# A change to a kernel

A Trainium2 kernel in Tile. Each change is traced through the code before it is run; then its result is given, and at the end why.

## The inputs

From the reference program:

~~~python
D_MODEL = 1024
BATCH = 1
SEQ = 512
DEPTH = 2
GRID_W = 64
CTX_LEN = 256
N_MIXERS = 2
GLA_HEADS = 4
GLA_DK = D_MODEL // 2
GLA_DV = D_MODEL
GLA_DK_HEAD = GLA_DK // GLA_HEADS
GLA_DV_HEAD = GLA_DV // GLA_HEADS
GLA_LOW_RANK = 16
GLA_GATE_NORM = 16.0
GLA_CHUNK = 64
ROPE_BASE = 10000.0
NA_HEADS = 16
NA_HEAD_DIM = D_MODEL // NA_HEADS
NA_KH = 8
NA_KW = 16
D_FF = 2816
CONV_W = 3
EPS = 1e-6
BLOCK = 128
MLA_HEADS = 8
MLA_NOPE = 64
MLA_ROPE = 32
MLA_V = 64
MLA_Q_RANK = 384
MLA_KV_RANK = 256
SB_HEADS = 8
SB_DIM = 64
RET_HEADS = 8
RET_DK = 64
RET_DV = 64
BRANCH_WIDTH = 512
N_BRANCH = 3
D_FF_2 = 4 * D_MODEL
IN_SIZES = (MLA_Q_RANK, MLA_KV_RANK, MLA_ROPE,
            SB_HEADS * SB_DIM, SB_HEADS * SB_DIM, SB_HEADS * SB_DIM,
            RET_HEADS * RET_DK, RET_HEADS * RET_DK, RET_HEADS * RET_DV, RET_HEADS * RET_DV,
            N_BRANCH * D_MODEL)
D_IN = sum(IN_SIZES)
_drawn_inputs = setup_inputs
def setup_inputs(seed=0):
    out = dict(first_inputs(seed))
    for name, value in second_inputs(seed + 1).items():
        if name != "x":
            out[name + "_2"] = value
    return out
def setup_inputs(seed=0):
    import zlib
    import numpy as np
    out = dict(_drawn_inputs(seed))
    spreads = {}
    factors = {'norm1_g': 4.853,
     'norm2_g': 4.669,
     'ffn_conv_b': 7.171,
     'gla_a_b': 4.37,
     'gla_norm_g': 8.0,
     'na_rpb': 8.0,
     'norm_mix_g_2': 2.799,
     'mla_q_norm_g_2': 8.0,
     'mla_kv_norm_g_2': 8.0,
     'ret_norm_g_2': 6.805,
     'final_norm_g_2': 8.12,
     'norm_mlp_g_2': 5.118}
    for name, (base, spread) in spreads.items():
        noise = np.random.default_rng([zlib.crc32(name.encode()), seed]).standard_normal(out[name].shape)
        drawn = base * np.exp(spread * noise) if base else spread * noise
        out[name] = __import__('jax').numpy.asarray(drawn.astype(out[name].dtype))
    for name, factor in factors.items():
        out[name] = (out[name] * factor).astype(out[name].dtype)
    return out
~~~

## The kernel

This version passes the check below. Parts that the changes do not touch are left out, as marked.

~~~python
from contextlib import ExitStack
import numpy as np
import concourse.bass as bass
import concourse.tile as tile
from concourse import mybir
F32 = mybir.dt.float32
F32R = mybir.dt.float32r
U32 = mybir.dt.uint32
I32 = mybir.dt.int32
AF = mybir.ActivationFunctionType
ALU = mybir.AluOpType
AX = mybir.AxisListType
PSUM = bass.MemoryType.PSUM
P = 128
NL = 512
NC = 256
NT = NL + NC
KD = 8
EPS = 1e-6
NEG = -1.0e30
VEC = {}
CON = {}
def _vec_layout():
    off = 0
    for name, n in (
        ("norm1_g", 16), ("norm2_g", 16), ("final_g", 8),
        ("conv_w", 2 * 3 * 22), ("conv_b", 2 * 22), ("gla_norm_g", 2),
        ("norm_mix_g", 16), ("mla_q_norm_g", 6), ("mla_kv_norm_g", 4),
        ("ret_norm_g", 8), ("norm_mlp_g", 16), ("final_norm_g", 8), ("ada_b", 96),
    ):
        VEC[name] = (off, n)
        off += n
    return off
NVEC = _vec_layout()
def _con_layout():
    off = 0
    for name, n in (
        ("ident", P), ("ones", P), ("invr", 1), ("invm", 1), ("sgr", 1), ("sgm", 1), ("pio2", 1),
        ("uf", P), ("ub", P), ("ident2", P),
        ("mask_sb", P), ("blk64", P), ("tri_sb", P), ("neg_sb", P), ("neg_mla", P), ("nones", P),
    ):
        CON[name] = (off, n)
        off += n
    return off
NCON = _con_layout()
NCON0 = CON["uf"][0]
SEGS = (8, 7, 7)
T2 = 16
TA = 13
LEVELS = (64, 32, 16, 8, 4, 2, 1)
def _constants():
# ... lines 52 to 54 left out
    def put(name, a):
        o, n = CON[name]
        c[:, o:o + n] = a
# ... lines 58 to 80 left out
    t = np.arange(NL)
    pos = np.where((i < 64)[:, None], (t // 64)[None, :], (t % 64)[None, :]).astype(np.float32)
    ang = (pos * inv[i % 32][:, None]).astype(np.float32)
    sg = np.where((i // 32) % 2 == 0, -1.0, 1.0)[:, None]
    rope = np.stack([np.cos(ang.astype(np.float64)), sg * np.sin(ang.astype(np.float64))], 1)
# ... lines 86 to 107 left out
def _fm(a):
    a = np.asarray(a)
    n = a.shape[0] // P
    return np.ascontiguousarray(a.reshape(n, P).T)
def _wt(w, kcs, gn):
    w = np.asarray(w)
    k, n = w.shape
    w = w.reshape(k // (P * kcs), kcs, P, n // gn, gn)
    return np.ascontiguousarray(w.transpose(3, 0, 2, 1, 4)).reshape(n // gn, k // (P * kcs), P, kcs * gn)
def _lay_out(inp):
# ... lines 118 to 133 left out
    def put(name, a):
        o, n = VEC[name]
        v[:, o:o + n] = a
# ... lines 137 to 169 left out
    out["na_rpb"] = rp.reshape(16, 1008)
    out["pos"] = np.ascontiguousarray(g["positions_2"])
    for l in range(2):
        w = g["w_in_2"][l]
# ... lines 174 to 189 left out
class Net:
    def __init__(self, tc, io):
        self.tc, self.nc, self.io = tc, tc.nc, io
        self.tap = lambda name, ap: None
    def sb(self, pool, shape, tag, bufs=1, dt=F32):
        return pool.tile(list(shape), dt, tag=tag, bufs=bufs, name=tag)
    def s2(self):
        return self.ps.tile([P, 1024], F32, tag="s2", bufs=2, name="s2")
    def mm(self):
        return self.ps.tile([P, 512], F32, tag="mm", bufs=self.nmm, name="mm")
    def con(self, name):
        o, n = CON[name]
        if o >= NCON0:
            b, t = self.cst2
            return t[:, o - b:o - b + n]
        return self.cst[:, o:o + n]
    def load_con(self, pool, first, last):
        b, e = CON[first][0], CON[last][0] + CON[last][1]
        t = pool.tile([P, e - b], F32, name="con_" + first)
        self.nc.scalar.dma_start(out=t, in_=self.io["con"][:, b:e])
        self.cst2 = (b, t)
    def vec(self, name, j, n=1):
        o, _ = VEC[name]
        return self.vecs[:, o + j:o + j + n]
    def weight(self, src, n):
        nc = self.nc
        st = self.W.tile([P, 1024], F32, tag="wst", bufs=2, name="wst")
        nc.sync.dma_start(out=st[:, :n], in_=src)
        hi = self.W.tile([P, 1024], F32R, tag="whi", bufs=3, name="whi")
        lo = self.W.tile([P, 1024], F32R, tag="wlo", bufs=3, name="wlo")
        nc.scalar.activation(out=hi[:, :n], in_=st[:, :n], func=AF.Copy)
        nc.vector.tensor_tensor(out=lo[:, :n], in0=st[:, :n], in1=hi[:, :n].bitcast(F32), op=ALU.subtract)
        return hi, lo
    def split(self, hi, lo, src):
        self.nc.scalar.activation(out=hi, in_=src, func=AF.Copy)
        self.nc.vector.tensor_tensor(out=lo, in0=src, in1=hi.bitcast(F32), op=ALU.subtract)
    def mm3(self, outs, whi, wlo, xs, first, last):
        nc = self.nc
        for o, (xh, xl) in zip(outs, xs):
            nc.tensor.matmul(o, whi, xh, start=first, stop=False)
        for o, (xh, xl) in zip(outs, xs):
            nc.tensor.matmul(o, whi, xl, start=False, stop=False)
        for o, (xh, xl) in zip(outs, xs):
            nc.tensor.matmul(o, wlo, xh, start=False, stop=last)
    def setup(self, ctx):
        tc, nc, io = self.tc, self.nc, self.io
        ent = ctx.enter_context
        self.C = ent(tc.tile_pool(name="const", bufs=1))
        self.W = ent(tc.tile_pool(name="wts", bufs=1))
        self.cst = self.C.tile([P, NCON0], F32, name="cst")
        self.vecs = self.C.tile([P, NVEC], F32, name="vecs")
        self.eps = self.C.tile([P, 1], F32, name="eps")
        nc.vector.memset(self.eps, EPS)
    def rstd(self, out, acc, n, feats):
        nc = self.nc
        ps = self.mm() if n <= 512 else self.s2()
        for o in range(0, n, 512):
            e = min(n, o + 512)
            nc.tensor.matmul(ps[:, o:e], self.con("ones"), acc[:, o:e], start=True, stop=True)
        nc.scalar.activation(out=out[:, :n], in_=ps[:, :n], func=AF.Ln, scale=1.0 / feats, bias=self.eps)
        nc.scalar.activation(out=out[:, :n], in_=out[:, :n], func=AF.Exp, scale=-0.5)
    def ada(self, sg):
        nc, io = self.nc, self.io
        ps = self.mm()
        for kc in range(KD):
            for half in range(2):
                st = self.W.tile([P, 1024], F32, tag="wst", bufs=2, name="wst")
# ... lines 257 to 261 left out
        t = self.W.tile([P, 1024], F32, tag="wst", bufs=2, name="wst")
        nc.vector.transpose(out=t[:, :512], in_=ps)
        m = self.C.tile([P, 16, 2], F32, name=f"mod{sg}")
# ... lines 265 to 267 left out
    def gains(self, sg, half, gname, l):
        nc = self.nc
        gs = self.C.tile([P, 8, 2], F32, name=f"gs{sg}")
        g = self.vec(gname, 8 * l, 8).unsqueeze(2).to_broadcast([P, 8, 2])
        nc.vector.scalar_tensor_tensor(out=gs, in0=self.mod[sg][:, 8 * half:8 * half + 8, :], scalar=1.0, in1=g,
                                       op0=ALU.add, op1=ALU.mult)
        return gs
    def sumsq(self, pool, x, k, lo, hi, tags):
        nc = self.nc
        acc = self.sb(pool, [P, NT], *tags["acc"])
        for j in range(k):
            if j == 0:
                nc.scalar.activation(out=acc[:, lo:hi], in_=x[:, j, lo:hi], func=AF.Square)
            else:
                sq = self.sb(pool, [P, NT], *tags["sq"])
                nc.scalar.activation(out=sq[:, lo:hi], in_=x[:, j, lo:hi], func=AF.Square)
                nc.vector.tensor_tensor(out=acc[:, lo:hi], in0=acc[:, lo:hi], in1=sq[:, lo:hi], op=ALU.add)
        return acc
    def modulate(self, pool, x, gs, sh, shoff, hh, hl, parts, tags, perm=False):
        nc = self.nc
        lo, hi = min(p[0] for p in parts), max(p[1] for p in parts)
        acc = self.sumsq(pool, x, KD, lo, hi, tags)
        rs = self.sb(pool, [P, NT], *tags["rs"])
        self.rstd(rs[:, lo:hi], acc[:, lo:hi], hi - lo, 1024)
        for j in range(KD):
# ... lines 293 to 295 left out
            for a, b, r in parts:
                nc.gpsimd.tensor_scalar(out=u[:, a:b], in0=t[:, a:b], scalar1=gs[:, j, r:r + 1],
                                        scalar2=sh[:, shoff + j, r:r + 1], op0=ALU.mult, op1=ALU.add)
            if perm:
                dst = [z[:, j, NC:NT].rearrange("p (b r c) -> p b r c", b=4, r=8) for z in (hh, hl)]
                src = u[:, NC:NT].rearrange("p (r b c) -> p b r c", r=8, b=4)
                for b in range(4):
                    nc.scalar.activation(out=dst[0][:, b], in_=src[:, b], func=AF.Copy)
                    nc.vector.tensor_tensor(out=dst[1][:, b], in0=src[:, b], in1=dst[0][:, b].bitcast(F32),
                                            op=ALU.subtract)
                self.split(hh[:, j, 0:NC], hl[:, j, 0:NC], u[:, 0:NC])
            else:
                self.split(hh[:, j, lo:hi], hl[:, j, lo:hi], u[:, lo:hi])
    def start(self, x):
        nc, io = self.nc, self.io
        c2 = self.C.tile([P, KD, 2], F32, name="c2")
# ... lines 312 to 317 left out
        self.scT = self.C.tile([P, KD, 32], F32, name="scT")
# ... lines 319 to 321 left out
    def gla(self, x, hh, hl, y, pool):
        nc, io = self.nc, self.io
        self.load_con(pool, "uf", "ident2")
        lev = pool.tile([P, len(LEVELS), P], F32, name="lev")
        nc.scalar.dma_start(out=lev, in_=io["lev"].rearrange("p (n q) -> p n q", q=P))
        rope = pool.tile([P, 2, NL], F32, name="rope")
        nc.scalar.dma_start(out=rope, in_=io["rope"].rearrange("p (n q) -> p n q", q=NL))
        a2 = pool.tile([64, 512], F32, name="a2")
        nc.scalar.dma_start(out=a2, in_=io["gla_a2"])
        xs = [[(hh[:, k, NC:NT], hl[:, k, NC:NT]), (hh[:, k, 0:NC], hl[:, k, 0:NC])] for k in range(KD)]
        u = pool.tile([64, NT], F32, name="u")
# ... lines 333 to 342 left out
        def proj(piece):
            whi, wlo = self.weight(io["gla_qkr"][piece, 0], 1024)
            pl, pc = self.mm(), self.mm()
            for k in range(KD):
                self.mm3([pl, pc[:, :NC]], whi[:, P * k:P * k + P], wlo[:, P * k:P * k + P], xs[k], k == 0, k == KD - 1)
            return pl, pc
        def chunks(t):
            return t.rearrange("p (n c) -> p n c", c=P)
        for h in range(4):
            qk = self.sb(pool, [P, 2, NT], "qk", 2)
            raw = self.sb(pool, [P, 2, NT], "E", 3)
            for i, sc in ((0, P ** -0.5), (1, 1.0)):
                pl, pc = proj(h + 4 * i)
                nc.scalar.activation(out=raw[:, i, 0:NL], in_=pl, func=AF.Copy, scale=sc)
                nc.scalar.activation(out=qk[:, i, 0:NC], in_=pc[:, :NC], func=AF.Copy, scale=sc)
            sw = self.sb(pool, [P, 2, NT], "E", 3)
            for b in range(4):
# ... lines 360 to 367 left out
            for d in range(2):
# ... lines 369 to 372 left out
                l = self.sb(pool, [P, NT], "gl", 2)
                nc.scalar.activation(out=l, in_=z[:, :NT], func=AF.Abs)
                nc.scalar.activation(out=l, in_=l, func=AF.Exp, scale=-1.0)
                nc.scalar.activation(out=l, in_=l, func=AF.Ln, bias=1.0)
                nc.vector.scalar_tensor_tensor(out=l, in0=z[:, :NT], scalar=0.0, in1=l, op0=ALU.min, op1=ALU.subtract)
                cp = self.s2()
                for n in range(6):
# ... lines 380 to 384 left out
            A = self.sb(pool, [P, 6, P], "A", 1)
# ... lines 386 to 391 left out
            for ln, hw in enumerate(LEVELS):
                nb = NT // (2 * hw)
                E = self.sb(pool, [P, 2, NT], "E", 3)
                def half(t, s):
                    return t.rearrange("p (n s h) -> p n s h", s=2, h=hw)[:, :, s, :]
                def mid(t, s, e):
                    return half(t, s)[:, :, e:e + 1].to_broadcast([P, nb, hw])
                b, c = bc[:, 0, :], bc[:, 1, :]
                bm, cm = mid(b, 0, hw - 1), mid(c, 1, 0)
                nc.vector.tensor_tensor(out=half(E[:, 0, :], 1), in0=half(b, 1), in1=bm, op=ALU.subtract)
                nc.vector.tensor_tensor(out=half(E[:, 0, :], 0), in0=half(c, 0), in1=cm, op=ALU.subtract)
                nc.vector.tensor_tensor(out=half(E[:, 1, :], 0), in0=bm, in1=half(b, 0), op=ALU.subtract)
                nc.vector.tensor_tensor(out=half(E[:, 1, :], 1), in0=cm, in1=half(c, 1), op=ALU.subtract)
                nc.scalar.activation(out=E, in_=E, func=AF.Exp)
                nc.gpsimd.tensor_tensor(out=E, in0=E, in1=qk, op=ALU.mult)
                lp = self.s2()
                for n in range(6):
                    nc.tensor.matmul(lp[:, n * P:n * P + P], E[:, 1, n * P:n * P + P], E[:, 0, n * P:n * P + P],
                                     start=True, stop=True)
                nc.vector.copy_predicated(A, lev[:, ln:ln + 1, :].bitcast(U32).to_broadcast([P, 6, P]),
                                          chunks(lp[:, :NT]))
            self.tap(f"A{h}", A)
# ... lines 414 to 434 left out
            F = []
            S = []
            for d in range(2):
# ... lines 438 to 440 left out
                nc.vector.tensor_tensor(out=chunks(f[:, 1, :]), in0=last.to_broadcast([P, 6, P]), in1=chunks(bd),
                                        op=ALU.subtract)
                nc.scalar.activation(out=f[:, 1, :], in_=f[:, 1, :], func=AF.Exp)
                nc.scalar.activation(out=f[:, 0, :], in_=bd, func=AF.Exp)
                dec = self.sb(pool, [P, 6], "dec", 2)
                nc.vector.tensor_copy(dec, chunks(f[:, 0, :])[:, :, (P - 1) * (1 - d)])
# ... lines 447 to 516 left out
    def ffn(self, l, x, hh, hl, sg, pool, parts):
        nc, io = self.nc, self.io
        lo, hi = min(p[0] for p in parts), max(p[1] for p in parts)
        mod = self.mod[sg]
        def proj(piece):
            outs = [self.mm() for _ in parts]
            whi, wlo = self.weight(io[f"ffn_in{l}"][piece, 0], 1024)
            for k in range(KD):
                self.mm3([o[:, :b - a] for o, (a, b, r) in zip(outs, parts)], whi[:, P * k:P * k + P],
                         wlo[:, P * k:P * k + P], [(hh[:, k, a:b], hl[:, k, a:b]) for a, b, r in parts],
                         k == 0, k == KD - 1)
            return outs
        c0 = 0
        for s, cnt in enumerate(SEGS):
            hid = []
            for n in range(c0, c0 + cnt):
                cv = self.sb(pool, [P, NT], "cv", 2)
                w0, w1, w2 = (self.vec("conv_w", 66 * l + 22 * i + n) for i in range(3))
                for o, (a, b, r) in zip(proj(n), parts):
                    nc.scalar.activation(out=cv[:, a:b], in_=o[:, :b - a], func=AF.Identity, scale=w1,
                                         bias=self.vec("conv_b", 22 * l + n))
                    nc.vector.scalar_tensor_tensor(out=cv[:, a + 1:b], in0=o[:, :b - a - 1], scalar=w0,
# ... lines 539 to 545 left out
                yl = self.sb(pool, [P, NT], "yl", 9, F32R)
                self.split(yh[:, lo:hi], yl[:, lo:hi], cv[:, lo:hi])
                hid.append((yh, yl))
            c0 += cnt
            self.block1_out(f"ffn_out{l}{s}", cnt, lambda k: hid[k][0], lambda k: hid[k][1], x, sg, 1, parts)
    def na(self, x, hh, hl, yh, yl, pool):
        nc, io = self.nc, self.io
        msk = pool.tile([P, 7, P], F32, name="namask")
        nc.scalar.dma_start(out=msk, in_=io["namask"].rearrange("p (n q) -> p n q", q=P))
        LAT, CTX = slice(NC, NT), slice(0, NC)
        KR = ((0, 2), (0, 3), (1, 4), (2, 4))
        BO = (0, 2, 2, 5)
        v = None
        for p in range(8):
# ... lines 560 to 563 left out
            for j in range(KD):
                self.mm3([pq], whi[:, P * j:P * j + P], wlo[:, P * j:P * j + P], [(hh[:, j, LAT], hl[:, j, LAT])],
                         j == 0, j == KD - 1)
            nc.scalar.activation(out=q, in_=pq, func=AF.Copy, scale=0.125)
            whi, wlo = self.weight(io["na_qk"][8 + p, 0], 1024)
            pl, pc = self.mm(), self.mm()
# ... lines 570 to 592 left out
            for e in range(2):
# ... lines 594 to 606 left out
                R = slice(64 * e, 64 * e + 64)
                for b in range(4):
# ... lines 609 to 614 left out
                    S = self.sb(pool, [P, 384], "S", 2)
                    m = self.sb(pool, [P, 4], "m", 4)
                    nc.vector.tensor_tensor_reduce(out=S[:, :w], in0=s[:, :w],
                                                   in1=bm[:, BO[b]:BO[b] + cnt].rearrange("p d i j -> p (d i j)"),
                                                   op0=ALU.add, op1=ALU.max, scale=1.0, scalar=-3.0e38,
                                                   accum_out=m[:, 0:1])
                    nc.vector.tensor_reduce(out=m[:, 1:2], in_=s[:, 512:768], op=ALU.max, axis=AX.X)
                    nc.vector.tensor_scalar(out=m[:, 0:1], in0=m[:, 0:1], scalar1=m[:, 1:2], scalar2=-1.0,
                                            op0=ALU.max, op1=ALU.mult)
                    pt = self.sb(pool, [P, 640], "P", 2)
                    nc.scalar.activation(out=pt[:, :w], in_=S[:, :w], func=AF.Exp, bias=m[:, 0:1], accum_out=m[:, 2:3])
                    nc.scalar.activation(out=pt[:, w:w + NC], in_=s[:, 512:768], func=AF.Exp, bias=m[:, 0:1],
                                         accum_out=m[:, 3:4])
                    nc.vector.tensor_tensor(out=m[:, 2:3], in0=m[:, 2:3], in1=m[:, 3:4], op=ALU.add)
# ... lines 629 to 634 left out
                    T = self.sb(pool, [P, 640], "T", 2)
# ... lines 636 to 640 left out
                    for i, n in enumerate(toks):
                        nc.tensor.matmul(po[R, b * P:b * P + P], v[:, n, P * (p % 2) + 64 * e:P * (p % 2) + 64 * e + 64],
                                         T[:, i * P:i * P + P], start=(i == 0), stop=(i == len(toks) - 1))
            self.split(yh[:, p, :], yl[:, p, :], po)
    def tables(self, keep, pool):
        nc, io = self.nc, self.io
        pos = self.sb(pool, [P, NL], "ta", TA, I32)
        nc.scalar.dma_start(out=pos, in_=io["pos"].to_broadcast([P, NL]))
        pf = self.sb(pool, [P, NL], "ta", TA)
        nc.vector.tensor_copy(pf, pos)
        magic = 12582912.0
        c1 = 6.28125
# ... lines 653 to 655 left out
        for name in ("r", "m"):
# ... lines 657 to 659 left out
            nc.vector.tensor_scalar(out=n, in0=a, scalar1=float(np.float32(1 / (2 * np.pi))), scalar2=magic,
                                    op0=ALU.mult, op1=ALU.add)
            nc.vector.tensor_scalar(out=n, in0=n, scalar1=magic, scalar2=None, op0=ALU.subtract)
            for c in (c1, c2, c3):
                nc.vector.scalar_tensor_tensor(out=a, in0=n, scalar=-c, in1=a, op0=ALU.mult, op1=ALU.add)
            nc.vector.tensor_scalar(out=a, in0=a, scalar1=3.1415925, scalar2=-3.1415925, op0=ALU.min, op1=ALU.max)
            sn = keep.tile([P, NL], F32, name="sin" + name)
            cs = keep.tile([P, NL], F32, name="cos" + name)
            nc.scalar.activation(out=n, in_=a, func=AF.Abs)
            nc.scalar.activation(out=cs, in_=n, func=AF.Sin, scale=-1.0, bias=self.con("pio2"))
            nc.scalar.activation(out=sn, in_=a, func=AF.Sin)
            nc.vector.tensor_scalar(out=sn, in0=sn, scalar1=self.con("sg" + name), scalar2=None, op0=ALU.mult)
# ... lines 672 to 674 left out
        self.qt = keep.tile([P, NL], F32, name="qt")
# ... lines 676 to 684 left out
        self.rc = keep.tile([P, 5, P], F32R, name="rc")
# ... lines 686 to 688 left out
    def norm2(self, pool, x, gname, l, xh, xl):
        nc = self.nc
        acc = self.sb(pool, [P, NL], "ta", TA)
        for j in range(KD):
            g = self.vec(gname, 8 * l + j)
            nc.scalar.activation(out=xh[:, j, :], in_=x[:, j, :], func=AF.Copy, scale=g)
            nc.vector.scalar_tensor_tensor(out=xl[:, j, :], in0=x[:, j, :], scalar=g, in1=xh[:, j, :].bitcast(F32),
                                           op0=ALU.mult, op1=ALU.subtract)
            if j == 0:
                nc.scalar.activation(out=acc, in_=x[:, j, :], func=AF.Square)
# ... lines 699 to 703 left out
    def rstd_tok(self, out, acc, feats):
        nc = self.nc
        ps = self.mm()
        for n in range(4):
            nc.tensor.matmul(ps[:, n:n + 1], acc[:, n * P:n * P + P], self.con("ones")[:, 0:1], start=True, stop=True)
        nc.scalar.activation(out=out, in_=ps[:, 0:4], func=AF.Ln, scale=1.0 / feats, bias=self.eps)
        nc.scalar.activation(out=out, in_=out, func=AF.Exp, scale=-0.5)
    def fproj(self, src, xs, kc, col0=0, stride=P, m=P, w=None):
        nc = self.nc
        whi, wlo = w or self.weight(src, kc * stride)
        o = self.mm()
        for k in range(kc):
            c = slice(k * stride + col0, k * stride + col0 + m)
            self.mm3([o[:m]], whi[:, c], wlo[:, c], [xs[k]], k == 0, k == kc - 1)
        return o
    def mix(self, l, x, xd, xh, xl, pool):
# ... lines 720 to 732 left out
        ma = lambda: self.ps.tile([P, NL], F32, tag="ma", bufs=4, name="ma")
        yps = lambda: self.ps.tile([P, NL], F32, tag="yp", bufs=1, name="yp")
        xs = [(xh[:, k, :], xl[:, k, :]) for k in range(KD)]
        def proj(piece):
            return self.fproj(io[f"w_in{l}"][piece, 0], xs, KD)
        def vproj(i):
            vs = []
            for half in range(2):
                v = self.sb(pool, [P, 4, 256], "v", 4)
                vs.append(v)
                w2 = [self.weight(io[f"w_v{l}"][2 * i + half, j], 1024) for j in range(2)]
                for n2 in range(2):
                    pv = self.mm()
                    for m in range(2):
                        n = 2 * n2 + m
                        o = pv[:, 256 * m:256 * m + 256]
                        for k in range(KD):
                            wh, wl = w2[k // 4]
                            ws = slice(256 * (k % 4), 256 * (k % 4) + 256)
                            a, b = xh[:, k, n * P:n * P + P], xl[:, k, n * P:n * P + P]
                            nc.tensor.matmul(o, a, wh[:, ws], start=(k == 0), stop=False)
                            nc.tensor.matmul(o, a, wl[:, ws], start=False, stop=False)
                            nc.tensor.matmul(o, b, wh[:, ws], start=False, stop=(k == KD - 1))
                        nc.scalar.activation(out=v[:, n, :], in_=o, func=AF.Copy, scale=rst[:, n:n + 1])
            return vs
        def scaled(out, ps, sc=None):
            if sc is None:
                nc.vector.tensor_tensor(out=out, in0=ps, in1=rsb, op=ALU.mult)
            else:
                nc.vector.scalar_tensor_tensor(out=out, in0=ps, scalar=sc, in1=rsb, op0=ALU.mult, op1=ALU.mult)
            return out
        def sbqk(p):
            return [scaled(tag("s6", 6), proj(piece), sc) for piece, sc in ((6 + p, 0.125), (10 + p, None))]
        cq, stats = [], []
        for lo, hi, gname in ((0, 3, "mla_q_norm_g"), (3, 5, "mla_kv_norm_g")):
            a2 = ta()
            for j in range(lo, hi):
                c = scaled(ta(), proj(j))
                g = self.vec(gname, (hi - lo) * l + j - lo)
                h1, l1 = ty(), ty()
                nc.scalar.activation(out=h1, in_=c, func=AF.Copy, scale=g)
                nc.vector.scalar_tensor_tensor(out=l1, in0=c, scalar=g, in1=h1.bitcast(F32), op0=ALU.mult,
                                               op1=ALU.subtract)
                cq.append((h1, l1))
                if j == lo:
                    nc.scalar.activation(out=a2, in_=c, func=AF.Square)
                else:
                    s = ta()
                    nc.scalar.activation(out=s, in_=c, func=AF.Square)
                    nc.gpsimd.tensor_tensor(out=a2, in0=a2, in1=s, op=ALU.add)
            stats.append(a2)
        cq, ckv = cq[:3], cq[3:]
        pk = proj(5)
        tk = tf()
        nc.vector.tensor_tensor(out=tk, in0=self.kt, in1=rsb, op=ALU.mult)
        t1 = tf()
        nc.vector.tensor_tensor(out=t1[64:128], in0=pk[0:64], in1=tk[0:64], op=ALU.mult)
        nc.vector.tensor_tensor(out=tk[64:128], in0=pk[64:128], in1=tk[64:128], op=ALU.mult)
        nc.vector.tensor_tensor(out=t1[64:128], in0=t1[64:128], in1=tk[64:128], op=ALU.add)
        kk = []
        for i in range(2):
            kh, kl = th(), th()
            self.split(kh[64:128], kl[64:128], t1[64:128])
            kk.append((kh, kl))
        rkv = ta()
        self.rstd(rkv, stats[1], NL, 256)
        rkt = self.sb(pool, [P, 4], "rkt", 1)
        self.rstd_tok(rkt, stats[1], 256)
        rq = ta()
        self.rstd(rq, stats[0], NL, 384)
        nc.vector.scalar_tensor_tensor(out=rq, in0=self.qt, scalar=96.0 ** -0.5, in1=rq, op0=ALU.mult, op1=ALU.mult)
        sb = [sbqk(0)]
        wk = self.weight(io[f"w_uk{l}"][0, 0], 1024)
        kraw = []
        for p in range(4):
            t = tag("k4", 4)
            nc.vector.tensor_tensor(out=t, in0=self.fproj(None, ckv, 2, P * p, 512, P, wk), in1=rkv, op=ALU.mult)
            kraw.append(t)
        vm = [self.sb(pool, [P, 4, 256], "v", 4) for _ in range(2)]
        wv = self.weight(io[f"w_uv{l}"][0, 0], 1024)
        for n in range(4):
            o = self.mm()
            for k in range(2):
                a, b = ckv[k][0][:, n * P:n * P + P], ckv[k][1][:, n * P:n * P + P]
                nc.tensor.matmul(o, a, wv[0][:, k * 512:k * 512 + 512], start=(k == 0), stop=False)
                nc.tensor.matmul(o, a, wv[1][:, k * 512:k * 512 + 512], start=False, stop=False)
                nc.tensor.matmul(o, b, wv[0][:, k * 512:k * 512 + 512], start=False, stop=(k == 1))
            for half in range(2):
                nc.scalar.activation(out=vm[half][:, n, :], in_=o[:, 256 * half:256 * half + 256], func=AF.Copy,
                                     scale=rkt[:, n:n + 1])
        qraw = []
        for p in range(4):
            wq = self.weight(io[f"w_uq{l}"][p, 0], 768)
            for e in range(2):
                q = x[:, 2 * p + e, :]
                nc.vector.tensor_tensor(out=q, in0=self.fproj(None, cq, 3, P * e, 256, P, wq), in1=rq, op=ALU.mult)
                qraw.append(q)
        def av(yp, e, v, h, a, sb):
            c = 64 * (h % 4)
            nc.tensor.matmul(yp[64 * e:64 * e + 64, sb * P:], v[h // 4][:, sb, c:c + 64], a, start=(sb == 0),
                             stop=True, skip_group_check=True)
        def gate(piece, t):
            scaled(t, proj(piece))
            nc.scalar.activation(out=t, in_=t, func=AF.Tanh, scale=0.5)
            return t
        def up(n, ys):
            for c in range(KD):
                if c % 2 == 0:
                    wb = self.weight(io[f"w_br{l}"][4 * n + c // 2, 0], 1024)
                yield c, self.fproj(None, ys, 4, P * (c % 2), 256, P, wb)
        def pairs(mk):
            return [(lambda a, b: (self.split(a, b, t), (a, b))[1])(th(), th()) for t in mk]
        def out_pair(src):
            y = (ty(), ty())
            self.split(y[0], y[1], src)
            return y
        ya = []
        blocks = [(h, b) for h in range(8) for b in range(4)]
        live = {}
        def mla_scores(h, b):
            e = h % 2
            if b == 0:
                qh, ql = th(), th()
                nc.scalar.activation(out=qh, in_=qraw[h], func=AF.Copy)
                nc.gpsimd.tensor_tensor(out=ql, in0=qraw[h], in1=qh.bitcast(F32), op=ALU.subtract)
                kh, kl = kk[e]
                self.split(kh[:64], kl[:64], kraw[h // 2][64 * e:64 * e + 64])
                live["q"] = (qh, ql)
            (qh, ql), (kh, kl) = live["q"], kk[e]
            w = (b + 1) * P
            s = ma()
            B = slice(b * P, b * P + P)
            nc.tensor.matmul(s[:, :w], qh[:, B], kh[:, :w], start=True, stop=False)
            nc.tensor.matmul(s[:, :w], qh[:, B], kl[:, :w], start=False, stop=False)
            nc.tensor.matmul(s[:, :w], ql[:, B], kh[:, :w], start=False, stop=True)
            nc.tensor.matmul(s[:, B], self.ident_r, self.neg_mla_r, start=False, stop=True, skip_group_check=True)
            m = self.sb(pool, [P, 2], "m", 6)
            nc.vector.tensor_reduce(out=m[:, 0:1], in_=s[:, :w], op=ALU.max, axis=AX.X)
            nc.vector.tensor_scalar(out=m[:, 0:1], in0=m[:, 0:1], scalar1=-1.0, scalar2=None, op0=ALU.mult)
            pt = ta()
            nc.scalar.activation(out=pt[:, :w], in_=s[:, :w], func=AF.Exp, bias=m[:, 0:1], accum_out=m[:, 1:2])
            nc.vector.reciprocal(out=m[:, 1:2], in_=m[:, 1:2])
            nc.vector.tensor_scalar(out=pt[:, :w], in0=pt[:, :w], scalar1=m[:, 1:2], scalar2=None, op0=ALU.mult)
            live[h, b] = pt
        def mla_av(h, b):
            e = h % 2
            if e == 0 and b == 0:
                live["yp"] = yps()
            yp, pt = live["yp"], live.pop((h, b))
            w = (b + 1) * P
            tp = ma()
            for c in range(b + 1):
                nc.tensor.transpose(tp[:, c * P:c * P + P], pt[:, c * P:c * P + P], self.con("ident"))
            T = ta()
            nc.scalar.activation(out=T[:, :w], in_=tp[:, :w], func=AF.Copy)
            c0 = 64 * (h % 4)
            for c in range(b + 1):
                nc.tensor.matmul(yp[64 * e:64 * e + 64, b * P:b * P + P], vm[h // 4][:, c, c0:c0 + 64],
                                 T[:, c * P:c * P + P], start=(c == 0), stop=(c == b), skip_group_check=True)
            if e == 1 and b == 3:
                ya.append(out_pair(yp))
        LAG = 2
        for i in range(len(blocks) + LAG):
            if i < len(blocks):
                mla_scores(*blocks[i])
            if i >= LAG:
                mla_av(*blocks[i - LAG])
        for i in range(4):
            self.tap(f"ya{i}", ya[i][0].bitcast(F32))
        sb += [sbqk(p) for p in (1, 2)]
        sv = vproj(0)
        merged = [gate(26 + c, x[:, c, :]) for c in range(KD)]
        yb = []
        for p in range(4):
            if p == 1:
                sb.append(sbqk(3))
            (qh, ql), (kh, kl) = pairs(sb[p])
            yp = yps()
            for e in range(2):
                h = 2 * p + e
                R = slice(64 * e, 64 * e + 64)
                zs, sps = {}, {}
                for blk in ((2, 3), (1,), (0,)):
                    zt = ma()
                    pos = 0
                    for s in blk:
                        w = NL - s * P
                        z = zt[:, pos:pos + w]
                        S = slice(s * P, s * P + P)
                        nc.tensor.matmul(z, kh[R, S], qh[R, s * P:], start=(pos == 0), stop=False, skip_group_check=True)
                        nc.tensor.matmul(z, kh[R, S], ql[R, s * P:], start=False, stop=False, skip_group_check=True)
                        nc.tensor.matmul(z, kl[R, S], qh[R, s * P:], start=False, stop=True, skip_group_check=True)
                        zs[s] = (z, pos)
                        pos += w
                    l1 = ta()
                    nc.scalar.activation(out=l1[:, :pos], in_=zt[:, :pos], func=AF.Abs)
                    nc.scalar.activation(out=l1[:, :pos], in_=l1[:, :pos], func=AF.Exp, scale=-1.0)
                    nc.scalar.activation(out=l1[:, :pos], in_=l1[:, :pos], func=AF.Ln, bias=1.0)
                    nc.vector.scalar_tensor_tensor(out=l1[:, :pos], in0=zt[:, :pos], scalar=0.0, in1=l1[:, :pos],
                                                   op0=ALU.max, op1=ALU.add)
                    sh, sl = ta(F32R), ta(F32R)
                    for s in blk:
                        o = zs[s][1]
                        nc.gpsimd.tensor_tensor(out=l1[:, o:o + P], in0=l1[:, o:o + P], in1=self.con("mask_sb"),
                                                op=ALU.mult)
                        sps[s] = (sh[:, o:o + NL - s * P], sl[:, o:o + NL - s * P])
                    self.split(sh[:, :pos], sl[:, :pos], l1[:, :pos])
                    for s in reversed(blk):
                        z = zs[s][0]
                        for s2 in range(s, 4):
                            wt = self.tri_sb_r if s2 == s else self.nones_r
                            for part in sps[s2]:
                                nc.tensor.matmul(z[:, (s2 - s) * P:], wt, part, start=False, stop=True,
                                                 skip_group_check=True)
                        nc.tensor.matmul(z[:, :P], self.ident_r, self.neg_sb_r, start=False, stop=True,
                                         skip_group_check=True)
                    nc.scalar.activation(out=l1[:, :pos], in_=zt[:, :pos], func=AF.Exp)
                    for s in blk:
                        o = zs[s][1]
                        zs[s] = (l1[:, o:o + NL - s * P],)
                for s in range(4):
                    av(yp, e, sv, h, zs[s][0], s)
            yb.append(out_pair(yp))
        for i in range(4):
            self.tap(f"yb{i}", yb[i][0].bitcast(F32))
        for c, u in up(0, ya):
            nc.vector.scalar_tensor_tensor(out=merged[c], in0=merged[c], scalar=1.0, in1=u, op0=ALU.add, op1=ALU.mult)
        rv = vproj(1)
        for n in range(4):
            for half in range(2):
                vh = rv[half][:, n, :].rearrange("p (h e) -> p h e", e=64)
                mu = self.sb(pool, [P, 4, 1], "mu", 2)
                nc.vector.tensor_reduce(out=mu[:, :, 0], in_=vh, op=ALU.add, axis=AX.X)
                nc.vector.tensor_scalar(out=mu, in0=mu, scalar1=1.0 / 64, scalar2=None, op0=ALU.mult)
                nc.vector.tensor_tensor(out=vh, in0=vh, in1=mu.to_broadcast([P, 4, 64]), op=ALU.subtract)
        rt, rg = [], []
        for p in range(4):
            qk = []
            for i in range(2):
                raw, sw = tag("s6", 6), tf()
                scaled(raw, proj(14 + 4 * i + p))
                for b in range(4):
                    nc.scalar.dma_start(out=sw[32 * b:32 * b + 32], in_=raw[32 * (b ^ 1):32 * (b ^ 1) + 32])
                nc.gpsimd.tensor_tensor(out=sw, in0=sw, in1=self.sinr, op=ALU.mult)
                nc.vector.tensor_tensor(out=raw, in0=raw, in1=self.cosr, op=ALU.mult)
                nc.vector.tensor_tensor(out=raw, in0=raw, in1=sw, op=ALU.add)
                qk.append(raw)
            rt.append(qk)
            rg.append(scaled(tag("k4", 4), proj(22 + p)))
        yc = []
        for p in range(4):
            (qh, ql), (kh, kl) = pairs(rt[p])
            yp = yps()
            for e in range(2):
                h = 2 * p + e
                R = slice(64 * e, 64 * e + 64)
                D = ta()
                nc.scalar.dma_start(out=D, in_=io["decay"][:, h * NL:h * NL + NL])
                for s in range(4):
                    w = NL - s * P
                    S = slice(s * P, s * P + P)
                    z = ma()[:, :w]
                    nc.tensor.matmul(z, kh[R, S], qh[R, s * P:], start=True, stop=False)
                    nc.tensor.matmul(z, kh[R, S], ql[R, s * P:], start=False, stop=False)
                    nc.tensor.matmul(z, kl[R, S], qh[R, s * P:], start=False, stop=True)
                    a = ta()
                    nc.vector.tensor_tensor(out=a[:, :w], in0=z, in1=D[:, :w], op=ALU.mult)
                    av(yp, e, rv, h, a[:, :w], s)
            sq = ta()
            nc.scalar.activation(out=sq, in_=yp, func=AF.Square)
            vp = ma()
            nc.tensor.matmul(vp, self.con("blk64"), sq, start=True, stop=True)
            rs = ta()
            nc.scalar.activation(out=rs, in_=vp, func=AF.Ln, bias=self.eps)
            nc.scalar.activation(out=rs, in_=rs, func=AF.Exp, scale=-0.5)
            nc.vector.tensor_tensor(out=rs, in0=yp, in1=rs, op=ALU.mult)
            g = rg[p]
            nc.scalar.activation(out=g, in_=g, func=AF.Silu)
            nc.vector.scalar_tensor_tensor(out=rs, in0=rs, scalar=self.vec("ret_norm_g", 4 * l + p), in1=g, op0=ALU.mult,
                                           op1=ALU.mult)
            yc.append(out_pair(rs))
        for i in range(4):
            self.tap(f"yc{i}", yc[i][0].bitcast(F32))
        def merge(c, g, u):
            nc.vector.scalar_tensor_tensor(out=g, in0=g, scalar=1.0, in1=u, op0=ALU.add, op1=ALU.mult)
            nc.gpsimd.tensor_tensor(out=merged[c], in0=merged[c], in1=g, op=ALU.add)
        for n, ys in ((1, yb), (2, yc)):
            us = up(n, ys)
            for c in range(KD):
                g = gate(26 + 8 * n + c, tf())
                merge(c, g, next(us)[1])
        ms = []
        for c in range(KD):
            self.tap(f"merged{c}", merged[c])
            mh, ml = ta(F32R), th()
            nc.scalar.activation(out=mh, in_=merged[c], func=AF.Copy, scale=0.5)
            nc.vector.scalar_tensor_tensor(out=ml, in0=merged[c], scalar=0.5, in1=mh.bitcast(F32), op0=ALU.mult,
                                           op1=ALU.subtract)
            ms.append((mh, ml))
        for n in range(KD):
            r = ta()
            nc.scalar.dma_start(out=r, in_=xd[:, n, :])
            o = self.fproj(io[f"w_out{l}"][n, 0], ms, KD)
            nc.vector.tensor_tensor(out=x[:, n, :], in0=r, in1=o, op=ALU.add)
    def mlp(self, l, x, xh, xl, pool):
        nc, io = self.nc, self.io
        acc = self.norm2(pool, x, "norm_mlp_g", l, xh, xl)
        rsb = self.sb(pool, [P, NL], "rsb", 1)
        self.rstd(rsb, acc, NL, 1024)
        xs = [(xh[:, k, :], xl[:, k, :]) for k in range(KD)]
        for s in range(4):
            hid = []
            for n in range(8):
                o = self.fproj(io[f"w_up{l}"][8 * s + n, 0], xs, KD)
                t = self.sb(pool, [P, NL], "ta", TA)
                nc.vector.scalar_tensor_tensor(out=t, in0=o, scalar=0.0, in1=rsb, op0=ALU.max, op1=ALU.mult)
                yh = self.sb(pool, [P, NL], "y", self.ny, F32R)
                yl = self.sb(pool, [P, NL], "y", self.ny, F32R)
                nc.gpsimd.tensor_tensor(out=t, in0=t, in1=t, op=ALU.mult)
                self.split(yh, yl, t)
                hid.append((yh, yl))
            for n in range(KD):
                o = self.fproj(io[f"w_dn{l}"][n, s], hid, KD)
                nc.vector.tensor_tensor(out=x[:, n, :], in0=x[:, n, :], in1=o, op=ALU.add)
class _Shift:
    def __init__(self, ap, off):
        self.ap, self.off = ap, off
    def __getitem__(self, key):
        return self.ap[key[0], slice(key[1].start - self.off, key[1].stop - self.off)]
def emit(tc, io):
    nc = tc.nc
    net = Net(tc, io)
    with ExitStack() as top:
        net.setup(top)
        LATP, CTXP = (NC, NT, 0), (0, NC, 1)
        with ExitStack() as b1:
            pool = lambda n: tc.tile_pool(name=n, bufs=1)
            net.nmm = 4
            net.ps = b1.enter_context(tc.tile_pool(name="psum1", bufs=1, space=PSUM))
            H = b1.enter_context(pool("H"))
            hh = H.tile([P, KD, NT], F32R, name="hh")
            hl = H.tile([P, KD, NT], F32R, name="hl")
            with ExitStack() as g:
                XY = g.enter_context(pool("XY"))
                with ExitStack() as gg:
                    G = gg.enter_context(tc.tile_pool(name="G", bufs=1))
                    x = net.sb(XY, [P, KD, NT], "xy")
                    net.start(x)
                    net.ada(0)
                    gs = net.gains(0, 0, "norm1_g", 0)
                    net.modulate(G, x, gs, net.mod[0], 8, hh, hl, [CTXP, LATP],
                                 dict(acc=("A", 1), rs=("v", 1), sq=("E", 3), hu=("F", 2)))
                    y = net.sb(XY, [P, KD, NT], "xy")
                    net.gla(x, hh, hl, y, G)
                    for sg in range(1, 6):
                        net.ada(sg)
                for k in range(KD):
                    net.split(hh[:, k, :], hl[:, k, :], y[:, k, :])
            with ExitStack() as f:
                X1 = f.enter_context(pool("X1"))
                x = X1.tile([P, KD, NT], F32, name="x1")
                for j in range(0, KD, 2):
                    nc.scalar.dma_start(out=x[:, j:j + 2, NC:NT], in_=io["xT"][:, j:j + 2, :])
                    nc.scalar.dma_start(out=x[:, j:j + 2, 0:NC], in_=io["cT"][:, j:j + 2, :])
                net.block1_out("gla_wo", KD, lambda k: hh[:, k, :], lambda k: hl[:, k, :], x, 1, 0, [LATP, CTXP])
                with pool("F0") as F:
                    gs = net.gains(2, 0, "norm2_g", 0)
                    net.modulate(F, x, gs, net.mod[1], 8, hh, hl, [CTXP, LATP],
                                 dict(acc=("acc", 1), rs=("rs", 1), sq=("cv", 2), hu=("hu", 2)))
                    net.ffn(0, x, hh, hl, 2, F, [LATP, CTXP])
                with pool("N") as N:
                    gs = net.gains(3, 0, "norm1_g", 1)
                    yh = N.tile([P, KD, NL], F32R, name="nyh")
                    yl = N.tile([P, KD, NL], F32R, name="nyl")
                    net.modulate(N, x, gs, net.mod[3], 8, hh, hl, [CTXP, LATP],
                                 dict(acc=("k", 2), rs=("v", 2), sq=("T", 2), hu=("P", 2)), perm=True)
                    net.na(x, hh, hl, yh, yl, N)
                    net.block1_out("na_wo", KD, lambda k: _Shift(yh[:, k], NC), lambda k: _Shift(yl[:, k], NC), x, 4, 0,
                                   [LATP], perm=True)
                X = top.enter_context(tc.tile_pool(name="x2", bufs=1, side="right"))
                x2 = X.tile([P, KD, NL], F32, name="x2")
                with pool("F1") as F:
                    gs = net.gains(5, 0, "norm2_g", 1)
                    net.modulate(F, x, gs, net.mod[4], 8, hh, hl, [LATP],
                                 dict(acc=("acc", 1), rs=("rs", 1), sq=("cv", 2), hu=("hu", 2)))
                    net.ffn(1, x, hh, hl, 5, F, [LATP])
                    acc = net.sumsq(F, x, KD, NC, NT, dict(acc=("acc", 1), sq=("cv", 2)))
                    rs = net.sb(F, [P, NT], "rs", 1)
                    net.rstd(rs[:, NC:NT], acc[:, NC:NT], NL, 1024)
                    for j in range(KD):
                        nc.vector.scalar_tensor_tensor(out=x2[:, j, :], in0=x[:, j, NC:NT], scalar=net.vec("final_g", j),
                                                       in1=rs[:, NC:NT], op0=ALU.mult, op1=ALU.mult)
        with ExitStack() as b2:
            net.nmm = 3
            net.ps = b2.enter_context(tc.tile_pool(name="psum2", bufs=1, space=PSUM))
            H = b2.enter_context(tc.tile_pool(name="H2", bufs=1))
            xh = H.tile([P, KD, NL], F32R, name="xh")
            xl = H.tile([P, KD, NL], F32R, name="xl")
            TB = b2.enter_context(tc.tile_pool(name="TB", bufs=1))
            DR = b2.enter_context(tc.tile_pool(name="spill", bufs=1, space=bass.MemoryType.DRAM))
            xd = DR.tile([P, KD, NL], F32, name="xd")
            for l in range(2):
                with tc.tile_pool(name=f"mix{l}", bufs=1) as G:
# ... lines 1136 to 1138 left out
                with tc.tile_pool(name=f"mlp{l}", bufs=1) as G:
                    net.ny = 20
                    net.mlp(l, x2, xh, xl, G)
            G = b2.enter_context(tc.tile_pool(name="fin", bufs=1))
# ... lines 1143 to 1157 left out
def kernel(**inputs):
# ... lines 1159 to 1163 left out
    for name, a in arrays.items():
        io[name] = nc.dram_tensor(name, a.shape, mybir.dt.from_np(a.dtype), kind="ExternalInput").ap()
    io["out"] = nc.dram_tensor("out", (P, KD, NL), F32, kind="ExternalOutput").ap()
# ... lines 1167 to 1172 left out
~~~

## The check

Each version is built for the chip and then run in the instruction-level simulator with its race detector on. The run must end, and the outputs must be finite and agree with the reference within bounds. A version can fail by a data race, a semaphore race, a deadlock, NaN or inf, wrong values, a read of memory that it has not written, or a refusal by the build. The simulator fills memory that was never written with NaN and refuses most reads of bytes that still belong to an earlier tile. Tile gives a tile its slot at its first write; tiles of one tag take their slots in the order in which the code first writes them, while other ready work may be reordered; a deadlock over slots is found when the kernel is built. The race detector takes semaphore waits and drains, with what follows from them, as order. Queue order serves between TensorE's matmuls and transposes, except in the row-tile case below; on another engine it does not order a compute instruction's write after an earlier compute instruction's read, whatever the distance. It also counts as data races, when nothing orders them, two engines on one PSUM bank and 32-partition quadrant, reads included; two matmuls from different row tiles of one tiling mode into one bank and quadrant; and two Pool instructions in which different Q7 cores both read or both write the same 16 partitions, the cores being counted from each operand's start partition. A wait on an engine's compute instruction covers its earlier compute instructions. Most reads of SBUF or PSUM bytes last written under another tensor's name are refused, padding included.

## Change 1, to the kernel above

~~~diff
--- before.py
+++ after.py
@@ -925,8 +925,9 @@
                         zs[s] = (z, pos)
                         pos += w
                     l1 = ta()
-                    nc.scalar.activation(out=l1[:, :pos], in_=zt[:, :pos], func=AF.Abs)
-                    nc.scalar.activation(out=l1[:, :pos], in_=l1[:, :pos], func=AF.Exp, scale=-1.0)
+                    nc.vector.scalar_tensor_tensor(out=l1[:, :pos], in0=zt[:, :pos], scalar=-1.0, in1=zt[:, :pos],
+                                                   op0=ALU.mult, op1=ALU.min)
+                    nc.scalar.activation(out=l1[:, :pos], in_=l1[:, :pos], func=AF.Exp)
                     nc.scalar.activation(out=l1[:, :pos], in_=l1[:, :pos], func=AF.Ln, bias=1.0)
                     nc.vector.scalar_tensor_tensor(out=l1[:, :pos], in0=zt[:, :pos], scalar=0.0, in1=l1[:, :pos],
                                                    op0=ALU.max, op1=ALU.add)
@@ -936,7 +937,9 @@
                         nc.gpsimd.tensor_tensor(out=l1[:, o:o + P], in0=l1[:, o:o + P], in1=self.con("mask_sb"),
                                                 op=ALU.mult)
                         sps[s] = (sh[:, o:o + NL - s * P], sl[:, o:o + NL - s * P])
-                    self.split(sh[:, :pos], sl[:, :pos], l1[:, :pos])
+                    nc.vector.tensor_copy(sh[:, :pos], l1[:, :pos])
+                    nc.vector.tensor_tensor(out=sl[:, :pos], in0=l1[:, :pos], in1=sh[:, :pos].bitcast(F32),
+                                            op=ALU.subtract)
                     for s in reversed(blk):
                         z = zs[s][0]
                         for s2 in range(s, 4):
~~~

### Trace

1. The diff, in order.
 - Hunk 1a: `nc.scalar.activation(out=l1[:, :pos], in_=zt[:, :pos], func=AF.Abs)` becomes `nc.vector.scalar_tensor_tensor(out=l1, in0=zt, scalar=-1.0, in1=zt, op0=ALU.mult, op1=ALU.min)`. It touches the `ta` tile `l1` in SBUF and the `ma` bank `zt` in PSUM.
 - Hunk 1b: the Exp on `l1` loses `scale=-1.0`.
 - Hunk 2: `self.split(sh, sl, l1)` becomes a VectorE `tensor_copy` into `sh` and the same VectorE subtract into `sl`. No tag, shape or buffer count changes.

2. Algebra of hunk 1. The old chain was |z|, then exp(-|z|), then ln(1+·), then max(z,0)+·. The new first line is min(-z, z) = -|z|, and Exp with scale 1 gives exp(-|z|). For z = 3, min(-3, 3) = -3; for z = -2, min(2, -2) = -2. The intended values are the same, with no overflow.

3. Loop values. For `blk` = (2, 3), s = 2 gives w = 256 at pos 0 and s = 3 gives w = 128 at pos 256, so pos ends at 384. For (1,), pos = 384; for (0,), pos = 512. `zt` is [128, 512] F32, exactly one 2 KiB bank. Columns 0..pos are all written by the three matmuls per s before the new read. In (2, 3), the start at pos 0 clears the bank's bits, and s = 3 at column 256 finds its bits clear and overwrites. No unwritten column is read.

4. Operand legality of the new VectorE line. Where do `in0` and `in1` live? `ma = lambda: self.ps.tile([P, NL], F32, tag="ma", ...)`, and `self.ps` is opened with `space=PSUM` as "psum2". Both `in0=zt[:, :pos]` and `in1=zt[:, :pos]` are therefore PSUM tensor inputs of one instruction. The Trainium skill's PSUM page says that a VectorE instruction may take at most one tensor input from PSUM, and that with two the second is read as zeros without an error.

5. Does an exception cover it? Pointer scalars do not count, but the scalar here is the immediate -1.0 and `in1` is a full tensor. The other exceptions are the match-value pairs, which this is not. Both inputs being the same access pattern is not listed as an exception. The printed neighbours keep to one PSUM tensor: `scaled` takes `in0=ps, in1=rsb`; the later combine takes `in0=zt, in1=l1`; the retention line takes `in0=z, in1=D`; `in0=yp, in1=rs` likewise. The new line is the only one printed with two.

6. Consequence if the rule were carried out rather than refused: the second input reads 0, giving min(-z, 0). For z = -2 that is 0, exp gives 1, and ln 2 = 0.693 stands in place of ln(1+e^-2) = 0.127. The softplus sums, then `z`, then yb would be wrong but finite. So the line is either turned away as an operand the hardware does not allow, or it gives wrong values on a machine that follows the rule. The skill describes the silicon and does not say what the builder checks.

7. Ordering around hunk 1. The matmul writes of `zt`, the new DVE read, the second DVE read and the later matmuls into `z` are all accesses to a Tile tile, so Tile places the semaphores and keeps engine pairs on that bank apart. DVE writes `l1`, ACT runs Exp and Ln in place, then DVE reads, each with a tracked dependency. `l1` gets its slot at the DVE write, in the same place in tag order as before.

8. Hunk 2. The `tensor_copy` goes from F32 SBUF to F32R SBUF. VectorE already writes F32R in `split` (its `lo` output), so rounding to F32R on a DVE write is in use. `sh` is written over 0:pos before `sh.bitcast(F32)` is read over the same range, under the same tile. The same-engine read-after-write between copy and subtract needs a semaphore on DVE, and Tile tracks RAW dependencies. The Pool mask multiply on `l1[:, o:o + P]` comes first and is a tracked write before the copy. The residual in `sl` is taken against the stored `sh`, so hi+lo still holds the value.

9. Slots: `l1`, `sh`, `sl` keep their order of first write in tag "ta", and no tile is added. The lambda `ta` itself is in left-out lines, but its calls are unchanged. Space is unchanged.

10. Weighing. Hunk 2 and the algebra of hunk 1 close. The one fault is `in0=zt, in1=zt`, two PSUM tensor inputs on VectorE, present in every trip and on every schedule. A refusal of the instruction at build is met before any number is computed, so it ranks first. Wrong values in the stick-breaking branch come second. A pass remains only if neither the builder nor the simulator holds the one-PSUM-input rule. The forecast is that the build refuses the kernel.

Verdict before the run: the build refuses it (chance of passing: 17 in 100).

### Result

The version was refused by the build.

~~~text
AssertionError: scalar_tensor_tensor: in0 and in1 cannot both be in PSUM; an instruction reads at most one non-scalar input from PSUM (copy one to SBUF first)
  line 1171, in kernel: emit(tc, io)
  line 1141, in emit: net.mix(l, x2, xd, xh, xl, G)
  line 928, in mix: nc.vector.scalar_tensor_tensor(out=l1[:, :pos], in0=zt[:, :pos], scalar=-1.0, in1=zt[:, :pos],
~~~

## Trying a fix

Steps 4 and 5 of the trace found this fault: the message's `in0` and `in1` at line 928 are both `zt[:, :pos]`, a PSUM tile. A repair must put one operand in SBUF; `l1` can hold the negation. No other printed line repeats the slip.

~~~diff
--- before.py
+++ after.py
@@ -926,6 +926,6 @@
                         pos += w
                     l1 = ta()
-                    nc.vector.scalar_tensor_tensor(out=l1[:, :pos], in0=zt[:, :pos], scalar=-1.0, in1=zt[:, :pos],
-                                                   op0=ALU.mult, op1=ALU.min)
+                    nc.vector.tensor_scalar(out=l1[:, :pos], in0=zt[:, :pos], scalar1=-1.0, scalar2=None, op0=ALU.mult)
+                    nc.vector.tensor_tensor(out=l1[:, :pos], in0=zt[:, :pos], in1=l1[:, :pos], op=ALU.min)
                     nc.scalar.activation(out=l1[:, :pos], in_=l1[:, :pos], func=AF.Exp)
                     nc.scalar.activation(out=l1[:, :pos], in_=l1[:, :pos], func=AF.Ln, bias=1.0)
~~~

Each patched instruction has one PSUM tensor input. The first writes -z into `l1`, the second takes min(z, -z), so Exp still receives -|z|. No tile or tag order changes, and the in-place step has the same form as other VectorE lines, with its dependency tracked. The remaining risk is the VectorE copy into F32R `sh`, which the refusal left untested; the subtract against the stored `sh` makes wrong values unlikely. Chance of passing: 91 in 100.

The patched version passed the check.

The run confirms that splitting the line cures the fault: each of the two VectorE instructions has one PSUM tensor input. It also accepts hunk 2, though not tested alone; nothing was run on a chip. Abs stays off ScalarE, with one more VectorE instruction than in change 1. "A repair must put one operand in SBUF" is too strong: an instruction with a single tensor input would also meet the rule.

## Why change 1 failed

The rule that decides the case is one non-scalar PSUM input per instruction. The builder asserts it, and the Trainium skill's PSUM page has the same limit for VectorE; naming the same access pattern twice is no exception. Before the change the `AF.Abs` activation on ScalarE had `zt` as its only tensor input, and the VectorE combine that follows pairs `zt` with `l1` from SBUF.

On a chip. The build refuses this version, so no program exists and nothing reaches a chip.

The trace in hindsight. The forecast was right, and by the true cause. Steps 4 and 5 decided it, by tracing `zt` to the PSUM pool and ruling out the exceptions. Step 6 left open whether the builder checks the rule, and step 10 ranked refusal first on a guess; the assertion settles that. The wrong values worked out in step 6 were not run. The F32 to F32R `tensor_copy` and the subtract of step 8 also stand in the patched version, so the check accepts them there. Step 9 rested on the left-out `ta` lambda, and the patched version calls it in the same order.

To carry over. When a VectorE instruction takes two tensor inputs, as when a ScalarE step on a PSUM tile is rewritten for VectorE, trace each to its pool: at most one may be in PSUM (the match-value pairs apart), even if both name the same bytes. Scalar operands do not count.
